# A change to a kernel

A Trainium2 kernel in raw Bass. Each change is traced through the code before it is run; then its result is given, and at the end why.

## The inputs

From the reference program:

~~~python
D_MODEL = 1024
BATCH = 1
SEQ = 1024
DEPTH = 1
CHUNK = 64
A_HEADS = 8
A_KV_HEADS = 2
A_HEAD_DIM = 64
A_GROUP = A_HEADS // A_KV_HEADS
A_WINDOW = 128
A_WIN_CHUNKS = A_WINDOW // CHUNK
A_KEYS = A_WIN_CHUNKS * CHUNK
B_HEADS = 4
B_HEAD_DIM = 128
CONV_WIDTH = 4
PEER_HEADS = 8
N_KEYS = 128
N_EXPERTS = N_KEYS * N_KEYS
PEER_QUERY_DIM = 256
PEER_TOPK = 16
PEER_TOKEN_BLOCK = 128
LN_EPS = 1e-5
NORM_EPS = 1e-6
DN_ALPHA = (2 * DEPTH) ** 0.25
DN_BETA = (8 * DEPTH) ** -0.25
A_Q_W = A_HEADS * A_HEAD_DIM
A_KV_W = A_KV_HEADS * A_HEAD_DIM
B_W = B_HEADS * B_HEAD_DIM
MIX_WIDTH = A_Q_W + B_W
IN_WIDTHS = (A_Q_W, A_KV_W, A_KV_W, 3 * B_W, B_W, B_HEADS, B_HEADS)
IN_PROJ_W = sum(IN_WIDTHS)
IN_SPLITS = tuple(int(s) for s in np.cumsum(IN_WIDTHS)[:-1])
kernel_name = 'hybrid_swa_gdn_peer_deepnorm'
_drawn_inputs = setup_inputs
def setup_inputs(seed: int = 0) -> dict:
    key = jax.random.key(seed)
    ks = jax.random.split(key, 20)
    f32 = jnp.float32
    L = DEPTH
    nrm = jax.random.normal
    x = nrm(ks[0], (BATCH, SEQ, D_MODEL), f32)
    ln_in_g = 1.0 + 0.02 * nrm(ks[1], (D_MODEL,), f32)
    ln_in_b = 0.02 * nrm(ks[2], (D_MODEL,), f32)
    col_scale = np.concatenate([np.ones(A_Q_W + A_KV_W), np.full(A_KV_W, DN_BETA),
                                np.ones(2 * B_W), np.full(B_W, DN_BETA),
                                np.ones(B_W + 2 * B_HEADS)]).astype(np.float32)
    w_in = nrm(ks[3], (L, D_MODEL, IN_PROJ_W), f32) * (D_MODEL ** -0.5) * jnp.asarray(col_scale)
    conv_w = nrm(ks[4], (L, CONV_WIDTH, 3 * B_W), f32) * (CONV_WIDTH ** -0.5)
    a_sinks = nrm(ks[5], (L, A_HEADS), f32)
    b_a_log = jnp.log(jax.random.uniform(ks[6], (L, B_HEADS), f32, minval=1.0, maxval=16.0))
    dt = jnp.exp(jax.random.uniform(ks[7], (L, B_HEADS), f32, minval=math.log(1e-3), maxval=math.log(1e-1)))
    b_dt_bias = dt + jnp.log(-jnp.expm1(-dt))
    b_norm_w = 1.0 + 0.02 * nrm(ks[8], (L, B_HEAD_DIM), f32)
    w_out = nrm(ks[9], (L, MIX_WIDTH, D_MODEL), f32) * (MIX_WIDTH ** -0.5) * DN_BETA
    ln1_g = 1.0 + 0.02 * nrm(ks[10], (L, D_MODEL), f32)
    ln1_b = 0.02 * nrm(ks[11], (L, D_MODEL), f32)
    w_query = nrm(ks[12], (L, D_MODEL, PEER_HEADS * PEER_QUERY_DIM), f32) * (D_MODEL ** -0.5)
    sub_keys = nrm(ks[13], (L, PEER_HEADS, 2, N_KEYS, PEER_QUERY_DIM // 2), f32) * ((PEER_QUERY_DIM // 2) ** -0.5)
    expert_u = nrm(ks[14], (L, N_EXPERTS, D_MODEL), f32) * (D_MODEL ** -0.5)
    expert_v = nrm(ks[15], (L, N_EXPERTS, D_MODEL), f32) * DN_BETA
    ln2_g = 1.0 + 0.02 * nrm(ks[16], (L, D_MODEL), f32)
    ln2_b = 0.02 * nrm(ks[17], (L, D_MODEL), f32)
    return {'x': x, 'ln_in_g': ln_in_g, 'ln_in_b': ln_in_b, 'w_in': w_in, 'conv_w': conv_w,
            'a_sinks': a_sinks, 'b_a_log': b_a_log, 'b_dt_bias': b_dt_bias, 'b_norm_w': b_norm_w,
            'w_out': w_out, 'ln1_g': ln1_g, 'ln1_b': ln1_b, 'w_query': w_query, 'sub_keys': sub_keys,
            'expert_u': expert_u, 'expert_v': expert_v, 'ln2_g': ln2_g, 'ln2_b': ln2_b}
def setup_inputs(seed=0):
    import zlib
    import numpy as np
    out = dict(_drawn_inputs(seed))
    spreads = {}
    factors = {'a_sinks': 4.608, 'b_norm_w': 3.216, 'ln2_g': 2.858, 'ln2_b': 2.874}
    for name, (base, spread) in spreads.items():
        noise = np.random.default_rng([zlib.crc32(name.encode()), seed]).standard_normal(out[name].shape)
        drawn = base * np.exp(spread * noise) if base else spread * noise
        out[name] = __import__('jax').numpy.asarray(drawn.astype(out[name].dtype))
    for name, factor in factors.items():
        out[name] = (out[name] * factor).astype(out[name].dtype)
    return out
~~~

## The kernel

This version passes the check below. Parts that the changes do not touch are left out, as marked.

~~~python
import concourse.bass as bass
from concourse import mybir
from collections import namedtuple
from contextlib import ExitStack
import numpy as np
P = 128
S = 1024
D = 1024
T = S // P
KD = D // P
CHUNK = 64
AH, AKV, AD = 8, 2, 64
BH, BD = 4, 128
# ... lines 14 to 17 left out
NCONV = 3 * BH
NZ = BH
# ... lines 20 to 94 left out
for _name, _n in (("ident", P), ("upto", P), ("after", P), ("decay_mask", P), ("ones", 1), ("chunk_of", 2),
# ... lines 96 to 109 left out
def constant_table():
# ... lines 111 to 116 left out
    put("ident", np.eye(P, dtype=np.float32))
    put("upto", (same & (r[:, None] <= r[None, :])).astype(np.float32))
# ... lines 119 to 140 left out
def build(nc, consts, x, ln_in_g, ln_in_b, w_in, conv_w, a_sinks, b_a_log, b_dt_bias, b_norm_w, w_out,
          ln1_g, ln1_b, w_query, sub_keys, expert_u, expert_v, ln2_g, ln2_b, out):
    fp32, u32 = mybir.dt.float32, mybir.dt.uint32
    ALU, ACT, AX = mybir.AluOpType, mybir.ActivationFunctionType, mybir.AxisListType
    ctx = ExitStack()
    with ctx:
        def sb(name, shape, dt=fp32, c=ctx):
            return c.enter_context(nc.sbuf_tensor(name, shape, dt))
        scope = [ctx]
        def sem(name):
            return scope[0].enter_context(nc.semaphore(name))
        s_dve = sem("s_dve")
        s_act = sem("s_act")
        s_pool = sem("s_pool")
        C = sb("C", [P, NCONST])
        def const(name):
            lo, hi = CONST_COLS[name]
            return C[:, lo:hi]
        ident = const("ident")
        banks = [ctx.enter_context(nc.psum_tensor(f"bank{i}", [P, 1024], fp32)) for i in range(4)]
# ... lines 161 to 163 left out
        gates = sb("gates", [P, 2, T, BH])
# ... lines 165 to 198 left out
        nl = sb("nl", [P, T * BH], c=a)[:, :]
# ... lines 200 to 203 left out
        hb = sb("hb", [P, 2, BH], c=a)
        gt = sb("gt", [P, 6, T * BH], c=a)
# ... lines 206 to 228 left out
        unit_ps = [banks[3][:, 0:512], banks[3][:, 512:1024]]
# ... lines 230 to 259 left out
        def act_first(act, v):
# ... lines 261 to 267 left out
            if c in CONVS:
                i = c - CONVS[0] + (TAPS - 1) * NCONV
                nc.scalar.activation(ybuf[:, u, 0:n], unit_ps[u][:, past:past + n], ACT.Copy,
                                     scale=cw[:, i:i + 1]).then_inc(p_tap0[u], 1)
# ... lines 272 to 276 left out
            else:
# ... lines 278 to 280 left out
                nc.scalar.activation(obuf[:, u, 0:n], ybuf[:, u, 0:n], ACT.Copy, scale=cw[:, NTAP:NTAP + 1]).then_inc(s_act, 1)
# ... lines 282 to 294 left out
        def dve_unit(dve, v):
# ... lines 296 to 302 left out
            for back in range(1, TAPS):
# ... lines 304 to 306 left out
                nc.vector.scalar_tensor_tensor(y, ps, cw[:, i:i + 1], y, ALU.mult, ALU.add).then_inc(s_dve, 1)
# ... lines 308 to 325 left out
        def late_act(act, i, norm_w):
# ... lines 327 to 338 left out
            else:
# ... lines 340 to 342 left out
                nc.scalar.activation(late_obuf[u], late_obuf[u], ACT.Copy, scale=norm_w).then_inc(s_act, 1)
# ... lines 344 to 348 left out
        with nc.Block() as block:
# ... lines 350 to 393 left out
            def _(dve):
# ... lines 395 to 406 left out
                def tile_factor(u):
                    dve.wait_ge(s_root, 1)
                    dve.sem_inc(s_root, -1)
                    nc.vector.tensor_scalar(st[:, u, 15:16], st[:, u, 12:13], st[:, u, 14:15], -1.0,
                                            ALU.mult, ALU.mult).then_inc(s_stats[u], 1)
                def tile_affine(u):
                    dve.wait_ge(s_norm[u], 1)
                    dve.sem_inc(s_norm[u], -1)
                    nc.vector.tensor_tensor(xin[:, u, :], xin[:, u, :], bc[:, 0:D], ALU.mult).then_inc(s_dve, 1)
# ... lines 416 to 437 left out
                tok = banks[2][:, 0:8 * T].rearrange("p (t g h) -> p t g h", g=2, h=BH)
                g4 = lambda i: gt[:, i, :].rearrange("p (t h) -> p t h", h=BH)
                nc.vector.tensor_tensor(g4(0), tok[:, :, 0, :], hb[:, 0, :].unsqueeze(1).to_broadcast([P, T, BH]),
# ... lines 441 to 443 left out
                nc.vector.scalar_tensor_tensor(gt[:, 1, :], gt[:, 0, :], -1.0, gt[:, 0, :], ALU.mult, ALU.min).then_inc(s_dve, 1)
# ... lines 445 to 465 left out
                nc.vector.tensor_tensor(nl, nl, gt[:, 4, :], ALU.mult).then_inc(s_dve, 1)
                dve.wait_ge(s_dve, 1)
                dve.sem_inc(s_dve, -1)
                nc.vector.tensor_tensor(nl, nl, gt[:, 1, :], ALU.mult).then_inc(s_dve, 1)
# ... lines 470 to 474 left out
                nc.vector.tensor_scalar(hb[:, 1, :], hb[:, 1, :], -1.0, None, ALU.mult).then_inc(s_dve, 1)
                dve.wait_ge(s_dve, 1)
                dve.sem_inc(s_dve, -1)
                nc.vector.tensor_tensor(gates[:, 0, :, :], g4(0), hb[:, 1, :].unsqueeze(1).to_broadcast([P, T, BH]),
                                        ALU.mult).then_inc(s_dve, 1)
# ... lines 480 to 484 left out
                nc.vector.reciprocal(gates[:, 1, :, :].rearrange("p t h -> p (t h)"), gt[:, 2, :]).then_inc(s_dve, 1)
# ... lines 486 to 490 left out
            def _(pe):
# ... lines 492 to 494 left out
                nc.tensor.transpose(banks[3][:, 512:512 + NTAP + 1], cwr[:, :], ident[0:NTAP + 1, 0:NTAP + 1]).then_inc(s_cw_ps, 1)
                for i in range(T):
# ... lines 497 to 501 left out
                    for k in range(KD):
                        last = nc.tensor.transpose(banks[u % 2][:, k * P:(k + 1) * P], xin[:, u, k * P:(k + 1) * P], ident)
# ... lines 504 to 509 left out
                for half in range(2):
                    for k in range(KD):
                        last = nc.tensor.matmul(banks[2][0:8, 512 * half:512 * half + 512], wab[:, k, :],
# ... lines 513 to 516 left out
                for t in range(T):
                    last = nc.tensor.transpose(banks[2][:, 8 * t:8 * t + 8], abT[:, t * P:(t + 1) * P], ident[0:8, 0:8])
# ... lines 519 to 521 left out
                for half in range(2):
                    pe.wait_ge(s_tr_free[1 - half], 1)
                    pe.sem_inc(s_tr_free[1 - half], -1)
                    for i in range(8):
                        last = nc.tensor.transpose(banks[1 - half][:, i * P:(i + 1) * P], raw_keys[:, 8 * half + i, :], ident)
# ... lines 527 to 530 left out
            def _(act):
# ... lines 532 to 537 left out
                nc.scalar.copy(cw, banks[3][:, 512:512 + NTAP + 1]).then_inc(s_cw, 1)
                def normalize(u):
                    act.wait_ge(s_stats[u], 1)
                    act.sem_inc(s_stats[u], -1)
                    nc.scalar.activation(xin[:, u, :], xin[:, u, :], ACT.Identity, bias=st[:, u, 15:16],
                                         scale=st[:, u, 14:15]).then_inc(s_norm[u], 1)
                def keep(i):
# ... lines 545 to 548 left out
                    nc.scalar.copy(hT[:, :, i * P:(i + 1) * P],
                                   banks[u % 2][:, :].rearrange("p (k n) -> p k n", n=P)).then_inc(s_act, 1)
# ... lines 551 to 567 left out
                nc.scalar.copy(abT[:, :], banks[2][0:8, :]).then_inc(s_abT, 1)
# ... lines 569 to 571 left out
                nc.scalar.activation(gt[:, 2, :], gt[:, 2, :], ACT.Exp, scale=-1.0).then_inc(s_act, 1)
# ... lines 573 to 575 left out
                nc.scalar.activation(gt[:, 3, :], gt[:, 1, :], ACT.Copy, bias=1.0).then_inc(s_act, 1)
# ... lines 577 to 585 left out
                for half in range(2):
                    act.wait_ge(s_keys_ps, 1)
                    act.sem_inc(s_keys_ps, -1)
                    nc.scalar.copy(turned_keys[:, 8 * half:8 * half + 8, :].rearrange("p a n -> p (a n)"),
                                   banks[1 - half][:, :]).then_inc(s_act, 1)
# ... lines 591 to 612 left out
        ML = view(0, 2, BH, P)
        wo = [view(0, D), view(3584, D)]
        vnew = view(1024, BH, P)
        qk_ch = view(1536, 12, P)
        kdec, kbe, vb = view(3072, BH, P), view(3584, BH, P), view(4096, BH, P)
        sq = view(4608, 8, P)
        wk = view(4608, 2 * BH, P)
        gU, bI = view(5632, BH, P), view(6144, BH, P)
        yT = view(5632, KD, P)
        DT = view(6656, BH, P)
        on = view(6656, BH, P)
        MT, intraT = view(7168, BH, P), view(7680, BH, P)
# ... lines 625 to 642 left out
        X, XT, Pm = (raw[:, CONV0 + 4 * i:CONV0 + 4 * i + 4, :] for i in range(3))
# ... lines 644 to 648 left out
        St = sb("St", [P, BH, P], c=b)
# ... lines 650 to 671 left out
        b0 = banks[0]
        g = [banks[1][:, 0:512], banks[1][:, 512:1024], banks[2][:, 0:512], banks[2][:, 512:1024]]
        acc_ps = banks[3]
        heads = lambda a: a.rearrange("p (h n) -> p h n", h=BH)
        flat = lambda a: a.rearrange("p a n -> p (a n)")
        SS, RS, EG = sml[:, 0:8], sml[:, 8:16], sml[:, 16:32]
        CO = sml[:, 32:52].rearrange("p (c h) -> p c h", h=BH)
        NG4, SO = sml[:, 52:56], sml[:, 56:60]
        e_gc, e_rest, e_last = EG[:, 0:4], EG[:, 4:8], EG[:, 8:16]
        MX, SE, DEN, RD = att[:, 0:8], att[:, 8:16], att[:, 16:24], att[:, 24:32]
        b_raw = sem("b_raw")
        b_raw_free = sem("b_raw_free")
        b_load = sem("b_load")
        b_h1n_free = sem("b_h1n_free")
        b_wo_last = sem("b_wo_last")
        b_wo0 = sem("b_wo0")
        b_wo1 = sem("b_wo1")
        b_wo_free0 = sem("b_wo_free0")
        b_wo_free1 = sem("b_wo_free1")
        b_pre_in = sem("b_pre_in")
        b_pr_free = sem("b_pr_free")
        b_pr_done = sem("b_pr_done")
        b_tok_raw = sem("b_tok_raw")
        b_squared = sem("b_squared")
        b_root_in = sem("b_root_in")
        b_root = sem("b_root")
        b_oroot_in = sem("b_oroot_in")
        b_oroot = sem("b_oroot")
        b_tok_done = sem("b_tok_done")
        b_tokT = sem("b_tokT")
        b_qkch = sem("b_qkch")
        b_gu = sem("b_gu")
        b_gexp = sem("b_gexp")
        b_arg = sem("b_arg")
        b_decayed = sem("b_decayed")
        b_kk = sem("b_kk")
        b_lvM = sem("b_lvM")
        b_lvP0 = sem("b_lvP0")
        b_lvP = sem("b_lvP")
        b_lvPs = sem("b_lvPs")
        b_lvQ = sem("b_lvQ")
        b_lvX = sem("b_lvX")
        b_wk_ps = sem("b_wk_ps")
        b_wk_done = sem("b_wk_done")
        b_vps = sem("b_vps")
        b_vnew = sem("b_vnew")
        b_o_ds = sem("b_o_ds")
        b_o_done = sem("b_o_done")
        b_osq = sem("b_osq")
        b_state = sem("b_state")
        b_on_ready = sem("b_on_ready")
        b_onT_ps = sem("b_onT_ps")
        b_yT_b = sem("b_yT_b")
        b_osq_in = sem("b_osq_in")
        b_sc_ps = sem("b_sc_ps")
        b_sc_s = sem("b_sc_s")
        b_pexp = sem("b_pexp")
# ... lines 729 to 792 left out
        def bc3(a, n=P):
            return a.unsqueeze(2).to_broadcast([a.shape[0], a.shape[1], n])
        def per_head(a):
            return a.unsqueeze(1).to_broadcast([P, BH, P])
# ... lines 797 to 816 left out
        with nc.Block() as block:
# ... lines 818 to 943 left out
            def _(pe):
                def level(l):
# ... lines 946 to 950 left out
                    for h in range(BH):
                        last = nc.tensor.matmul(g[0][:, h * P:(h + 1) * P], ML[:, l % 2, h, :], ident if l == 0 else X[:, h, :],
# ... lines 953 to 959 left out
                    for h in range(BH):
# ... lines 961 to 970 left out
                def turn_probs():
                    pe.wait_ge(b_pexp, 1)
                    pe.sem_inc(b_pexp, -1)
                    for i in range(8):
                        last = nc.tensor.transpose(b0[:, i * P:(i + 1) * P], pr[:, i // 2, (i % 2) * P:(i % 2 + 1) * P], ident)
# ... lines 976 to 984 left out
                def chunk_values(c):
                    lo = 64 * c
                    for h in range(BH):
                        last = nc.tensor.matmul(g[2][lo:lo + 64, h * P:(h + 1) * P], wk[:, BH + h, lo:lo + 64], St[:, h, :],
                                                start=True, stop=True)
                    last.then_inc(b_vps, 1)
                def chunk_output(c):
# ... lines 992 to 994 left out
                    for h in range(BH):
# ... lines 996 to 999 left out
                    for h in range(BH):
                        last = nc.tensor.matmul(g[0][:, h * P:(h + 1) * P], kdec[lo:lo + 64, h, :], vnew[lo:lo + 64, h, :],
# ... lines 1002 to 1015 left out
                def norm_rows(r, s_ready):
                    for i in range(2):
                        for c in range(KD):
                            j = (r + i) * KD + c
                            last = nc.tensor.matmul(banks[1 + i][:, c * P:(c + 1) * P],
                                                    ident[0:4 * KD, j:j + 1].to_broadcast([4 * KD, P]),
                                                    lnr[:, :], start=True, stop=True)
                    last.then_inc(s_ready, 1)
                def queries(q):
                    for i in range(2 * q, 2 * q + 2):
                        o = banks[1 + i // 8][:, (i % 8) * P:(i % 8 + 1) * P]
# ... lines 1027 to 1030 left out
                def sub_scores(half, s_ready):
                    for hp in range(8 * half, 8 * half + 8):
                        last = nc.tensor.matmul(banks[1 + half][:, (hp % 8) * P:(hp % 8 + 1) * P], qT[:, hp, :],
                                                turned_keys[:, hp, :], start=True, stop=True)
                    last.then_inc(s_ready, 1)
                def route(i, from_dram):
                    half, group = i % 2, i // 2
                    o = banks[1 + group // 2][:, 512 * (group % 2):512 * (group % 2) + 512]
                    if from_dram and i == 1:
                        pe.wait_ge(w_in, 16)
                        pe.sem_inc(w_in, -16)
                    for k in range(4 * half, 4 * half + 4):
                        w = w_part if from_dram and k == KD - 1 else wq[:, k, :]
                        last = nc.tensor.matmul(o, h1T[:, k, :], w[:, 512 * group:512 * group + 512], start=k == 0, stop=k == KD - 1)
                    if i in (3, 7):
                        last.then_inc(b_scores, 1)
                def piece(n, t, folded=True):
                    if n == 0:
                        pe.wait_ge(b_raw, 32)
                        pe.sem_inc(b_raw, -32)
                        for i in range(8):
                            nc.tensor.transpose(banks[1][:, i * P:(i + 1) * P], raw[:, CONV0 + i, :], ident)
                        for i in range(4):
                            last = nc.tensor.transpose(g[2][:, i * P:(i + 1) * P], raw[:, CONV0 + 8 + i, :], ident)
                        gate = gates[:, 0, t, :]
                        nc.tensor.matmul(g[3][:, 0:4], const("upto"), gate, start=True, stop=True)
                        nc.tensor.matmul(g[3][:, 4:8], const("after"), gate, start=True, stop=True)
                        for c in range(2):
                            nc.tensor.matmul(g[3][:, 8 + 4 * c:12 + 4 * c], const("chunk_of")[:, c:c + 1].to_broadcast([P, P]), gate,
                                             start=True, stop=True)
# ... lines 1061 to 1075 stand in the diff
                        turn_probs()
                    elif n == 3:
                        pe.wait_ge(b_qkch, 1)
                        pe.sem_inc(b_qkch, -1)
                        for h in range(BH):
                            nc.tensor.matmul(g[0][:, h * P:(h + 1) * P], qk_ch[:, 8 + h, :], qk_ch[:, 8 + h, :], start=True, stop=True)
                            nc.tensor.matmul(g[1][:, h * P:(h + 1) * P], qk_ch[:, 8 + h, :], qk_ch[:, h, :], start=True, stop=True)
                        nc.tensor.matmul(g[2], const("after"), bI, start=True, stop=True).then_inc(b_kk, 1)
                        values(0)
                    elif n == 4:
                        pe.wait_ge(b_pv_read, 1)
                        pe.sem_inc(b_pv_read, -1)
                        scores(1)
                        level(0)
                    elif n == 5:
                        level(1)
                    elif n == 6:
                        level(2)
                        turn_probs()
                    elif n == 7:
                        level(3)
                        values(1)
                    elif n == 8:
                        level(4)
                    elif n == 9:
                        level(5)
                    elif n == 10:
                        pe.wait_ge(b_lvX, 1)
                        pe.sem_inc(b_lvX, -1)
                        for h in range(BH):
                            nc.tensor.matmul(g[0][:, h * P:(h + 1) * P], XT[:, h, :], vb[:, h, :], start=True, stop=True)
                            last = nc.tensor.matmul(g[1][:, h * P:(h + 1) * P], kbe[:, h, :], XT[:, h, :], start=True, stop=True)
# ... lines 1108 to 1110 left out
                        for i in range(4):
                            last = nc.tensor.transpose(b0[:, 512 + i * P:512 + (i + 1) * P], ytok[:, i * P:(i + 1) * P], ident)
# ... lines 1113 to 1129 left out
                    elif n == 16:
                        pe.wait_ge(b_on_ready, 1)
                        pe.sem_inc(b_on_ready, -1)
                        for i in range(4):
                            last = nc.tensor.transpose(g[1][:, i * P:(i + 1) * P], on[:, i, :], ident)
# ... lines 1135 to 1153 left out
                    elif n == 22:
                        pe.wait_ge(b_h1, 1)
                        pe.sem_inc(b_h1, -1)
                        for k in range(KD):
                            last = nc.tensor.transpose(b0[:, k * P:(k + 1) * P], h1n[:, k * P:(k + 1) * P], ident)
# ... lines 1159 to 1178 left out
                    elif n == 48:
                        pe.wait_ge(b_fex, 1)
                        pe.sem_inc(b_fex, -1)
                        nc.tensor.transpose(b0[:, 2 * P:3 * P], flat(lists_for(t).fex), ident).then_inc(b_fexT, 1)
# ... lines 1183 to 1185 left out
                def turn_query(u):
                    hp, half = u // 2, u % 2
                    for i in range(4):
                        last = nc.tensor.transpose(acc_ps[:, i * P:(i + 1) * P], wq[:, 4 * half + i, hp * P:(hp + 1) * P], ident)
# ... lines 1190 to 1201 left out
                def turn_gates():
                    pe.wait_ge(g_w, 1)
                    pe.sem_inc(g_w, -1)
                    nc.tensor.transpose(b0[:, 0:P], gl[:, :], ident).then_inc(g_wT, 1)
                def seed():
# ... lines 1207 to 1209 left out
                    for n in range(2):
                        last = nc.tensor.matmul(acc_ps[:, 512 * n:512 * n + 512], const("ident_a"), h1c[:, 512 * n:512 * n + 512],
# ... lines 1212 to 1316 left out
                boundary_rows()
            @block.scalar
            def _(act):
                def probs(hh):
                    act.wait_ge(b_sc_s, 1)
                    act.sem_inc(b_sc_s, -1)
                    for i in range(4):
                        h = 4 * hh + i
                        nc.scalar.activation(pr[:, i, CHUNK:CHUNK + 192], sc[:, i, :], ACT.Exp, bias=MX[:, h:h + 1],
                                             scale=float(AD) ** -0.5, accum_out=DEN[:, h:h + 1]).then_inc(s_act, 1)
                    act.wait_ge(s_act, 4)
                    act.sem_inc(s_act, -4)
                    act.sem_inc(b_pexp, 1)
                    nc.scalar.activation(SE[:, 4 * hh:4 * hh + 4], SE[:, 4 * hh:4 * hh + 4], ACT.Exp).then_inc(s_act, 1)
                    act.wait_ge(s_act, 1)
                    act.sem_inc(s_act, -1)
                    act.sem_inc(b_exp_s, 1)
                def turned():
                    act.wait_ge(b_prT_ps, 1)
                    act.sem_inc(b_prT_ps, -1)
                    nc.scalar.copy(flat(prT), b0[:, :]).then_inc(b_prT_done, 1)
                def level():
                    act.wait_ge(b_lvP, 1)
                    act.sem_inc(b_lvP, -1)
                    nc.scalar.copy(flat(Pm), g[0]).then_inc(b_lvPs, 1)
                def piece(n, t, folded=True):
# ... lines 1343 to 1358 stand in the diff
                        act.sem_inc(b_tokT, -1)
                        nc.scalar.copy(flat(qk_ch[:, 0:8, :]), banks[1][:, :]).then_inc(s_act, 1)
                        nc.scalar.copy(flat(qk_ch[:, 8:12, :]), g[2]).then_inc(s_act, 1)
                        act.wait_ge(s_act, 2)
                        act.sem_inc(s_act, -2)
                        act.sem_inc(b_qkch, 1)
                        act.wait_ge(b_arg, 1)
                        act.sem_inc(b_arg, -1)
                        nc.scalar.activation(flat(DT), g[3], ACT.Exp).then_inc(b_decayed, 1)
                        turned()
                    elif n == 5:
                        level()
                        probs(1)
                    elif n == 6:
                        level()
                        turned()
                    elif n in (7, 8, 9):
                        level()
                    elif n == 10:
                        act.wait_ge(b_wk_ps, 1)
                        act.sem_inc(b_wk_ps, -1)
                        act.sem_inc(b_wo_free0, 1)
                        act.sem_inc(b_wo_free1, 1)
                        nc.scalar.copy(flat(wk), banks[1][:, :]).then_inc(b_wk_done, 1)
                        act.wait_ge(b_yaT_ps, 1)
                        act.sem_inc(b_yaT_ps, -1)
                        nc.scalar.copy(flat(yT[:, 0:4, :]), b0[:, 512:1024]).then_inc(b_yT_a, 1)
# ... lines 1386 to 1392 stand in the diff
                        nc.scalar.activation(SO, SO, ACT.Sqrt).then_inc(b_oroot, 1)
                    elif n == 20:
                        act.wait_ge(b_lroot_in, 1)
                        act.sem_inc(b_lroot_in, -1)
                        nc.scalar.activation(stb[:, 14:15], stb[:, 14:15], ACT.Sqrt).then_inc(b_lroot, 1)
                    elif n == 21:
                        act.wait_ge(b_norm_in, 1)
                        act.sem_inc(b_norm_in, -1)
                        nc.scalar.activation(pre[:, :], pre[:, :], ACT.Identity, bias=stb[:, 15:16], scale=stb[:, 14:15]).then_inc(b_normed, 1)
                    elif n == 22:
                        act.wait_ge(b_h1T_ps, 1)
                        act.sem_inc(b_h1T_ps, -1)
                        nc.scalar.copy(flat(h1T), b0[:, :]).then_inc(b_h1T, 1)
                    elif n == 26 and not folded:
                        act.wait_ge(b_q_ps, 1)
                        act.sem_inc(b_q_ps, -1)
                        nc.scalar.copy(flat(qT[:, 0:8, :]), banks[1][:, :]).then_inc(b_qT, 1)
                    elif n == 30 and not folded:
                        act.wait_ge(b_q_ps, 1)
                        act.sem_inc(b_q_ps, -1)
                        nc.scalar.copy(flat(qT[:, 8:16, :]), banks[2][:, :]).then_inc(b_qT, 1)
                    elif n == 39:
                        act.wait_ge(b_soft, 1)
                        act.sem_inc(b_soft, -1)
                        best = lists_for(t).best
                        nc.scalar.activation(best, best, ACT.Exp).then_inc(b_exped, 1)
# ... lines 1419 to 1472 left out
                def norm():
                    act.wait_ge(t_norm_in, 1)
                    act.sem_inc(t_norm_in, -1)
                    nc.scalar.activation(pre[:, :], pre[:, :], ACT.Identity, bias=st2[:, 15:16], scale=st2[:, 14:15]).then_inc(t_normed, 1)
# ... lines 1477 to 1574 left out
            def _(dve):
                def soften(hh, t):
                    dve.wait_ge(b_sc_ps, 1)
                    dve.sem_inc(b_sc_ps, -1)
                    for i in range(4):
                        nc.vector.scalar_tensor_tensor(sc[:, i, :], const("dist"), -float(AD) ** 0.5 * 2.0 ** -(4 * hh + i + 1),
                                                       b0[:, 256 * i:256 * i + 192], ALU.mult, ALU.add).then_inc(s_dve, 1)
# ... lines 1582 to 1588 left out
                    nc.vector.reduce_max(mx, sc[:, :, :], AX.X).then_inc(s_dve, 1)
# ... lines 1590 to 1594 left out
                    nc.vector.tensor_scalar(mx, mx, -float(AD) ** -0.5, None, ALU.mult).then_inc(s_dve, 1)
# ... lines 1596 to 1605 left out
                def divide(hh):
# ... lines 1607 to 1617 left out
                    nc.vector.tensor_tensor(ytok[:, 256 * hh:256 * hh + 256].rearrange("p (h d) -> p h d", d=AD),
                                            b0[:, 0:256].rearrange("p (h d) -> p h d", d=AD), bc3(r, AD), ALU.mult).then_inc(s_dve, 1)
                    dve.wait_ge(s_dve, 1)
                    dve.sem_inc(s_dve, -1)
                def mask(l):
                    nc.vector.tensor_tensor(ML[:, l % 2, :, :], MT, per_head(const("level")[:, l * P:(l + 1) * P]), ALU.mult).then_inc(s_dve, 1)
# ... lines 1624 to 1626 left out
                def grow(l):
                    if l == 0:
                        dve.wait_ge(b_lvP0, 1)
                        dve.sem_inc(b_lvP0, -1)
                        nc.vector.tensor_tensor(X, per_head(ident), heads(g[0]), ALU.subtract).then_inc(s_dve, 1)
                        nc.vector.tensor_tensor(XT, per_head(ident), ML[:, 0, :, :], ALU.subtract).then_inc(s_dve, 1)
                        dve.wait_ge(s_dve, 2)
                        dve.sem_inc(s_dve, -2)
                    else:
                        dve.wait_ge(b_lvQ, 1)
                        dve.sem_inc(b_lvQ, -1)
                        nc.vector.tensor_tensor(XT, XT, heads(g[2]), ALU.subtract).then_inc(s_dve, 1)
                        if l < 5:
                            nc.vector.tensor_tensor(X, X, heads(g[1]), ALU.subtract).then_inc(s_dve, 1)
# ... lines 1641 to 1643 left out
                def new_values(c):
# ... lines 1645 to 1647 left out
                    nc.vector.tensor_tensor(vnew[lo:lo + 64, :, :], wk[lo:lo + 64, 0:BH, :], heads(g[2])[lo:lo + 64],
                                            ALU.subtract).then_inc(b_vnew, 1)
                def new_state(c):
                    nc.vector.tensor_tensor(St[:, :, :], St[:, :, :], bc3(e_last[:, 4 * c:4 * c + 4]), ALU.mult).then_inc(s_dve, 1)
                    dve.wait_ge(s_dve, 1)
                    dve.sem_inc(s_dve, -1)
                    nc.vector.tensor_tensor(St[:, :, :], St[:, :, :], heads(g[0]), ALU.add).then_inc(s_dve, 1)
# ... lines 1655 to 1664 left out
                    nc.vector.tensor_scalar(st[:, 14:15], st[:, 13:14], LN_EPS, None, ALU.add).then_inc(s_dve, 1)
                    dve.wait_ge(s_dve, 1)
                    dve.sem_inc(s_dve, -1)
                    dve.sem_inc(s_root_in, 1)
                def norm_factors(st, s_root, s_norm_in):
                    dve.wait_ge(s_root, 1)
                    dve.sem_inc(s_root, -1)
                    nc.vector.reciprocal(st[:, 14:15], st[:, 14:15]).then_inc(s_dve, 1)
                    dve.wait_ge(s_dve, 1)
                    dve.sem_inc(s_dve, -1)
                    nc.vector.tensor_scalar(st[:, 15:16], st[:, 12:13], st[:, 14:15], -1.0, ALU.mult, ALU.mult).then_inc(s_dve, 1)
                    dve.wait_ge(s_dve, 1)
                    dve.sem_inc(s_dve, -1)
                    dve.sem_inc(s_norm_in, 1)
                def find(h0, h1, values, order, ids):
                    for h in range(h0, h1):
                        nc.vector.max_index(ids[:, h, 0:8], order[:, h, 0:8], values(h)).then_inc(s_dve, 1)
                    dve.wait_ge(s_dve, h1 - h0)
                    dve.sem_inc(s_dve, -(h1 - h0))
                    for h in range(h0, h1):
                        nc.vector.match_replace(values(h), order[:, h, 0:8], values(h), LEAST).then_inc(s_dve, 1)
                    dve.wait_ge(s_dve, h1 - h0)
                    dve.sem_inc(s_dve, -(h1 - h0))
                score = lambda hp: banks[1 + hp // 8][:, (hp % 8) * P:(hp % 8 + 1) * P]
                def piece(n, t):
# ... lines 1690 to 1707 stand in the diff
                        dve.sem_inc(b_root_in, 1)
                        dve.wait_ge(b_pr_free, 1)
                        dve.sem_inc(b_pr_free, -1)
                        pad()
                        soften(0, t)
                    elif n == 2:
                        dve.wait_ge(b_root, 1)
                        dve.sem_inc(b_root, -1)
                        dve.wait_ge(b_gexp, 1)
                        dve.sem_inc(b_gexp, -1)
                        nc.vector.reciprocal(RS, RS).then_inc(s_dve, 1)
                        dve.wait_ge(s_dve, 1)
                        dve.sem_inc(s_dve, -1)
                        nc.vector.tensor_scalar(CO[:, 0, :], RS[:, 0:4], float(BD) ** -0.5, None, ALU.mult).then_inc(s_dve, 1)
                        nc.vector.tensor_copy(CO[:, 2, :], RS[:, 4:8]).then_inc(s_dve, 1)
                        nc.vector.tensor_tensor(CO[:, 3, :], RS[:, 4:8], e_rest, ALU.mult).then_inc(s_dve, 1)
                        nc.vector.tensor_tensor(CO[:, 4, :], RS[:, 4:8], e_gc, ALU.mult).then_inc(s_dve, 1)
                        dve.wait_ge(s_dve, 4)
                        dve.sem_inc(s_dve, -4)
                        nc.vector.tensor_tensor(CO[:, 1, :], CO[:, 0, :], e_gc, ALU.mult).then_inc(s_dve, 1)
                        nc.vector.tensor_tensor(CO[:, 4, :], CO[:, 4, :], beta, ALU.mult).then_inc(s_dve, 1)
                        dve.wait_ge(s_dve, 2)
                        dve.sem_inc(s_dve, -2)
# ... lines 1731 to 1739 stand in the diff
                        dve.sem_inc(b_pv_read, 1)
                        pad()
                        dve.wait_ge(b_decayed, 1)
                        dve.sem_inc(b_decayed, -1)
                        dve.wait_ge(b_kk, 1)
                        dve.sem_inc(b_kk, -1)
                        nc.vector.tensor_tensor(MT, DT, heads(g[2]), ALU.mult).then_inc(s_dve, 1)
                        dve.wait_ge(s_dve, 1)
                        dve.sem_inc(s_dve, -1)
                        nc.vector.tensor_tensor(MT, MT, heads(g[0]), ALU.mult).then_inc(s_dve, 1)
                        dve.wait_ge(s_dve, 1)
                        dve.sem_inc(s_dve, -1)
                        nc.vector.tensor_tensor(intraT, DT, heads(g[1]), ALU.mult).then_inc(s_dve, 1)
                        dve.wait_ge(s_dve, 1)
                        dve.sem_inc(s_dve, -1)
                        mask(0)
                        mask(1)
                    elif n == 5:
                        grow(0)
                        soften(1, t)
                    elif n in (6, 7, 8, 9):
                        grow(n - 5)
                        mask(n - 4)
                    elif n == 10:
                        grow(5)
                        divide(1)
                        dve.sem_inc(b_ya, 1)
                        dve.sem_inc(b_pr_done, 1)
                    elif n == 11:
                        new_values(0)
                    elif n == 12:
                        dve.wait_ge(b_o_ds, 1)
                        dve.sem_inc(b_o_ds, -1)
                        new_state(0)
                        dve.sem_inc(b_state, 1)
                    elif n == 13:
                        new_values(1)
                    elif n == 14:
                        dve.wait_ge(b_o_ds, 1)
                        dve.sem_inc(b_o_ds, -1)
                        dve.sem_inc(b_osq_in, 1)
                        if streamed(t):
                            dve.sem_inc(w_free, 1)
                        new_state(1)
                        nc.vector.tensor_copy(vtok[:, 1, :], vtok[:, 0, :]).then_inc(s_dve, 1)
# ... lines 1785 to 1795 stand in the diff
                        dve.sem_inc(b_oroot_in, 1)
                    elif n == 16:
                        dve.wait_ge(b_oroot, 1)
                        dve.sem_inc(b_oroot, -1)
                        nc.vector.reciprocal(SO, SO).then_inc(s_dve, 1)
                        dve.wait_ge(s_dve, 1)
                        dve.sem_inc(s_dve, -1)
                        nc.vector.tensor_tensor(on, heads(g[3]), bc3(SO), ALU.mult).then_inc(b_on_ready, 1)
                    elif n == 17:
                        dve.wait_ge(b_onT_ps, 1)
                        dve.sem_inc(b_onT_ps, -1)
                        nc.vector.tensor_tensor(yT[:, 4:8, :], zt, heads(g[1]), ALU.mult).then_inc(s_dve, 1)
                        dve.wait_ge(s_dve, 1)
                        dve.sem_inc(s_dve, -1)
                        dve.sem_inc(b_yT_b, 1)
                        dve.sem_inc(b_raw_free, 1)
                        dve.sem_inc(b_o_done, 1)
                    elif n == 20:
                        dve.wait_ge(b_mix_ps, 1)
                        dve.sem_inc(b_mix_ps, -1)
                        dve.wait_ge(b_pre_in, 16)
                        dve.sem_inc(b_pre_in, -16)
                        nc.vector.scalar_tensor_tensor(pre[:, :], pre[:, :], ALPHA, b0[:, :], ALU.mult, ALU.add).then_inc(s_dve, 1)
                        dve.wait_ge(s_dve, 1)
                        dve.sem_inc(s_dve, -1)
                        statistics(pre, stb, b_lroot_in)
                    elif n == 21:
                        norm_factors(stb, b_lroot, b_norm_in)
                    elif n == 22:
# ... lines 1825 to 1828 left out
                        nc.vector.tensor_tensor(pre[:, :], pre[:, :], banks[1][:, :], ALU.mult).then_inc(s_dve, 1)
                        dve.wait_ge(s_dve, 1)
                        dve.sem_inc(s_dve, -1)
                        nc.vector.tensor_tensor(h1n[:, :], pre[:, :], banks[2][:, :], ALU.add).then_inc(s_dve, 1)
# ... lines 1833 to 1865 left out
                    elif n == 37:
                        nc.vector.tensor_copy(ftop.rearrange("p h q k -> p (h q k)"), flat(itop)).then_inc(s_dve, 1)
                        dve.wait_ge(s_dve, 1)
                        dve.sem_inc(s_dve, -1)
                        nc.vector.tensor_scalar(ftop[:, :, 0, :], ftop[:, :, 0, :], float(NK), None, ALU.mult).then_inc(s_dve, 1)
# ... lines 1871 to 1906 left out
                    elif 40 <= n <= 47:
                        h = n - 40
                        halves = ((0, NFIRST, const("iota_first"), eq_first, first), (8, NCAND, const("iota50"), eq, cid))
# ... lines 1910 to 1915 left out
                        for rank, width, places, hits, ids in halves:
                            nc.vector.tensor_tensor(hits, hits, ids[:, h, :].unsqueeze(1).to_broadcast([P, 8, width]),
                                                    ALU.mult).then_inc(s_dve, 1)
                        dve.wait_ge(s_dve, 2)
                        dve.sem_inc(s_dve, -2)
                        for rank, width, places, hits, ids in halves:
                            nc.vector.reduce_sum(fex[:, h, rank:rank + 8], hits, AX.X).then_inc(s_dve, 1)
# ... lines 1923 to 1926 left out
                    elif n == 48:
                        dve.wait_ge(g_indexfree, 1)
                        dve.sem_inc(g_indexfree, -1)
                        nc.vector.tensor_copy(eidx_n[:, :], flat(fex)).then_inc(s_dve, 1)
                        dve.wait_ge(b_exped, 1)
                        dve.sem_inc(b_exped, -1)
                        nc.vector.reduce_sum(den[:, 0, :], best, AX.X).then_inc(s_dve, 1)
# ... lines 1934 to 1938 left out
                        nc.vector.tensor_tensor(egate_n[:, :].rearrange("p (h k) -> p h k", h=PH), best,
                                                den[:, 1, :].unsqueeze(2).to_broadcast([P, PH, TOPK]), ALU.mult).then_inc(s_dve, 1)
# ... lines 1941 to 1950 left out
                def dot(t, c, rows=h1c[:, :]):
                    dve.wait_ge(g_u[c % NU], u_arrived(t, c))
                    ins = nc.vector.tensor_tensor_reduce(out=U[:, c % NU, :], in0=U[:, c % NU, :], in1=rows, scale=1.0,
                                                         scalar=0.0, op0=ALU.mult, op1=ALU.add, accum_out=dots[:, 0, c:c + 1])
# ... lines 1955 to 1958 left out
                def dot_halves(t, c, rows):
                    dve.wait_ge(g_u[c % NU], u_arrived(t, c))
                    for half in range(2):
                        lo = D // 2 * half
                        ins = nc.vector.tensor_tensor_reduce(out=U[:, c % NU, lo:lo + D // 2], in0=U[:, c % NU, lo:lo + D // 2],
                                                             in1=rows[:, lo:lo + D // 2], scale=1.0, scalar=0.0, op0=ALU.mult,
                                                             op1=ALU.add, accum_out=dots[:, half, c:c + 1])
# ... lines 1966 to 1985 left out
                def scale_gates():
                    dve.wait_ge(g_gelu, 1)
                    dve.sem_inc(g_gelu, -1)
                    nc.vector.tensor_tensor(gl[:, :], gl[:, :], egate[:, :], ALU.mult).then_inc(s_dve, 1)
# ... lines 1990 to 1995 left out
                def norm():
# ... lines 1997 to 2000 left out
                    nc.vector.tensor_tensor(pre[:, :], pre[:, :], banks[1][:, :], ALU.mult).then_inc(s_dve, 1)
                    dve.wait_ge(s_dve, 1)
                    dve.sem_inc(s_dve, -1)
                    nc.vector.tensor_tensor(pre[:, :], pre[:, :], banks[2][:, :], ALU.add).then_inc(s_dve, 1)
# ... lines 2005 to 2040 left out
                nc.vector.tensor_scalar(sink[:, 1, :], sink[:, 0, :], float(AD) ** 0.5, None, ALU.mult).then_inc(s_dve, 1)
# ... lines 2042 to 2102 left out
~~~

## The check

Each version is built for the chip and then run in the instruction-level simulator with its race detector on. The run must end, and the outputs must be finite and agree with the reference within bounds. A version can fail by a data race, a semaphore race, a deadlock, NaN or inf, wrong values, a read of memory that it has not written, or a refusal by the build. The simulator fills memory that was never written with NaN and refuses most reads of bytes that still belong to an earlier tile.

## Change 1, to the kernel above

~~~diff
--- before.py
+++ after.py
@@ -1061,15 +1061,15 @@
                         nc.tensor.transpose(g[3][:, 128:256], raw[:, AV, :], ident).then_inc(b_tok_raw, 1)
                         scores(0)
                     elif n == 2:
-                        pe.wait_ge(b_tok_done, 1)
-                        pe.sem_inc(b_tok_done, -1)
+                        pe.wait_ge(b_tok_done, 2)
+                        pe.sem_inc(b_tok_done, -2)
                         for i in range(8):
                             nc.tensor.transpose(banks[1][:, i * P:(i + 1) * P], qk_tok[:, i, :], ident)
                         for i in range(4):
                             last = nc.tensor.transpose(g[2][:, i * P:(i + 1) * P], qk_tok[:, 8 + i, :], ident)
                         last.then_inc(b_tokT, 1)
-                        pe.wait_ge(b_gu, 1)
-                        pe.sem_inc(b_gu, -1)
+                        pe.wait_ge(b_gu, 2)
+                        pe.sem_inc(b_gu, -2)
                         nc.tensor.matmul(g[3], const("ones").to_broadcast([P, P]), gU, start=True, stop=False)
                         nc.tensor.matmul(g[3], const("upto"), bc3(NG4), start=False, stop=False)
                         nc.tensor.matmul(g[3], ident, per_head(const("decay_mask")), start=False, stop=True).then_inc(b_arg, 1)
@@ -1343,16 +1343,31 @@
                     if n == 0:
                         act.wait_ge(b_tok_raw, 1)
                         act.sem_inc(b_tok_raw, -1)
-                        nc.scalar.activation(flat(sq), banks[1][:, :], ACT.Square).then_inc(b_squared, 1)
+                        for i in range(8):
+                            nc.scalar.activation(sq[:, i, :], banks[1][:, i * P:(i + 1) * P], ACT.Square,
+                                                 accum_out=SS[:, i:i + 1]).then_inc(b_squared, 1)
                         nc.scalar.activation(EG, g[3][:, 0:16], ACT.Exp).then_inc(s_act, 1)
                         nc.scalar.copy(vtok[:, 0, :], g[3][:, 128:256]).then_inc(s_act, 1)
                         act.wait_ge(s_act, 2)
                         act.sem_inc(s_act, -2)
                         act.sem_inc(b_gexp, 1)
+                        for h in range(BH):
+                            nc.scalar.activation(gU[:, h, :], const("upto"), ACT.Copy,
+                                                 scale=gates[:, 0, t, h:h + 1]).then_inc(s_act, 1)
+                            nc.scalar.activation(bI[:, h, :], ident, ACT.Copy, scale=gates[:, 1, t, h:h + 1]).then_inc(s_act, 1)
+                        act.wait_ge(s_act, 2 * BH)
+                        act.sem_inc(s_act, -2 * BH)
+                        act.sem_inc(b_gu, 1)
                     elif n == 1:
                         act.wait_ge(b_root_in, 1)
                         act.sem_inc(b_root_in, -1)
                         nc.scalar.activation(RS, SS, ACT.Sqrt).then_inc(b_root, 1)
+                        for h in range(BH):
+                            nc.scalar.activation(vb[:, h, :], g[2][:, h * P:(h + 1) * P], ACT.Copy,
+                                                 scale=gates[:, 1, t, h:h + 1]).then_inc(s_act, 1)
+                        act.wait_ge(s_act, BH)
+                        act.sem_inc(s_act, -BH)
+                        act.sem_inc(b_tok_done, 1)
                         probs(0)
                     elif n == 2:
                         act.wait_ge(b_tokT, 1)
@@ -1386,7 +1401,9 @@
                     elif n == 14:
                         act.wait_ge(b_osq_in, 1)
                         act.sem_inc(b_osq_in, -1)
-                        nc.scalar.activation(flat(on), g[3], ACT.Square).then_inc(b_osq, 1)
+                        for h in range(BH):
+                            nc.scalar.activation(on[:, h, :], g[3][:, h * P:(h + 1) * P], ACT.Square,
+                                                 accum_out=SO[:, h:h + 1]).then_inc(b_osq, 1)
                     elif n == 15:
                         act.wait_ge(b_oroot_in, 1)
                         act.sem_inc(b_oroot_in, -1)
@@ -1690,18 +1707,10 @@
                     beta = gates[:, 1, t, :]
                     top, itop, ftop, cand, cid, best, ibest, fbest, fex, den, eq, first, eq_first = lists_for(t)
                     if n == 0:
-                        nc.vector.tensor_tensor(gU, per_head(const("upto")), bc3(gates[:, 0, t, :]), ALU.mult).then_inc(s_dve, 1)
-                        nc.vector.tensor_tensor(bI, per_head(ident), bc3(beta), ALU.mult).then_inc(s_dve, 1)
-                        nc.vector.tensor_scalar(NG4, gates[:, 0, t, :], -1.0, None, ALU.mult).then_inc(s_dve, 1)
-                        dve.wait_ge(s_dve, 3)
-                        dve.sem_inc(s_dve, -3)
-                        dve.sem_inc(b_gu, 1)
+                        nc.vector.tensor_scalar(NG4, gates[:, 0, t, :], -1.0, None, ALU.mult).then_inc(b_gu, 1)
                     elif n == 1:
-                        dve.wait_ge(b_squared, 1)
-                        dve.sem_inc(b_squared, -1)
-                        nc.vector.reduce_sum(SS, sq, AX.X).then_inc(s_dve, 1)
-                        dve.wait_ge(s_dve, 1)
-                        dve.sem_inc(s_dve, -1)
+                        dve.wait_ge(b_squared, 8)
+                        dve.sem_inc(b_squared, -8)
                         nc.vector.tensor_scalar(SS, SS, NORM_EPS, None, ALU.add).then_inc(s_dve, 1)
                         dve.wait_ge(s_dve, 1)
                         dve.sem_inc(s_dve, -1)
@@ -1731,9 +1740,8 @@
                         for dst, src, i in ((qk_tok[:, 0:4, :], g[0], 0), (qk_tok[:, 4:8, :], g[0], 1), (qk_tok[:, 8:12, :], g[1], 2),
                                             (kdec, g[1], 3), (kbe, g[1], 4)):
                             nc.vector.tensor_tensor(dst, heads(src), bc3(CO[:, i, :]), ALU.mult).then_inc(s_dve, 1)
-                        nc.vector.tensor_tensor(vb, heads(g[2]), bc3(beta), ALU.mult).then_inc(s_dve, 1)
-                        dve.wait_ge(s_dve, 6)
-                        dve.sem_inc(s_dve, -6)
+                        dve.wait_ge(s_dve, 5)
+                        dve.sem_inc(s_dve, -5)
                         dve.sem_inc(b_tok_done, 1)
                     elif n == 4:
                         divide(0)
@@ -1785,11 +1793,8 @@
                         dve.wait_ge(s_dve, 1)
                         dve.sem_inc(s_dve, -1)
                     elif n == 15:
-                        dve.wait_ge(b_osq, 1)
-                        dve.sem_inc(b_osq, -1)
-                        nc.vector.reduce_sum(SO, on, AX.X).then_inc(s_dve, 1)
-                        dve.wait_ge(s_dve, 1)
-                        dve.sem_inc(s_dve, -1)
+                        dve.wait_ge(b_osq, BH)
+                        dve.sem_inc(b_osq, -BH)
                         nc.vector.tensor_scalar(SO, SO, 1.0 / BD, NORM_EPS, ALU.mult, ALU.add).then_inc(s_dve, 1)
                         dve.wait_ge(s_dve, 1)
                         dve.sem_inc(s_dve, -1)
~~~

### Trace

1. The hunks in order.
 - PE n==2: `b_tok_done` and `b_gu` are each waited at 2 and lowered by 2.
 - ACT n==0: one Square over `banks[1]` becomes eight, with `accum_out=SS[:, i:i+1]`, each raising `b_squared`. Eight Copy activations fill `gU` and `bI`, counted on `s_act`, then raise `b_gu`.
 - ACT n==1: four Copy activations fill `vb` from `g[2]`, then raise `b_tok_done`.
 - ACT n==14: four Squares of `g[3]` into `on`, accumulating into `SO`, each raising `b_osq`.
 - DVE n==0: only `NG4` remains, raising `b_gu`. DVE n==1: `b_squared` waited at 8, no reduction.
 - DVE n==2: `vb` removed, `s_dve` count 6 becomes 5. DVE n==15: `b_osq` waited at BH = 4, no reduction.

2. `b_gu`: are two increments collected each tile? DVE gives one at `NG4` completion and ACT gives one after `act.wait_ge(s_act, 2 * BH)`. PE sees 0, then 1 in either order, then 2, and lowers to 0. Could tile 1's increment arrive before tile 0's wait is spent? ACT at n==2 passes `act.wait_ge(b_arg, 1)`, raised by a PE matmul after the decrement. DVE at n==4 passes `b_decayed`, raised after `b_arg`. Both engines are therefore past tile 0's decrement before their next n==0. The same holds for a middle tile and the last.

3. `b_tok_done`: ACT gives one at n==1 and DVE one at n==2. PE waits 2. ACT's next increment comes after `b_tokT`, which PE raises after the decrement; DVE's next comes after `b_kk`, later still. No stray increment can meet the wait.

4. `b_squared`: i = 0..7 gives 8 completions; DVE waits 8 and subtracts 8. The next tile's Squares follow ACT's `b_root_in` wait, which DVE raises after the subtraction. `b_osq`: h = 0..3 gives 4, `BH` is 4, and the next round follows `b_oroot_in`. Both balance.

5. `s_act` on ACT n==0: EG and vtok give 2, waited and removed; then h = 0..3 with two instructions each gives 8, waited and removed. On n==1 `vb` gives 4, waited and removed before `probs(0)`, whose own `act.wait_ge(s_act, 4)` therefore starts from 0. DVE n==2 now issues three `qk_tok` slices, `kdec` and `kbe`: 5, matching the wait.

6. Does any new wait close a cycle? ACT n==0 needs only `b_tok_raw` from PE n==0. ACT n==1 needs `b_root_in`, which DVE raises after `b_squared` = 8, already issued in n==0. The `vb` writes need no further wait. `probs(0)` needs `b_sc_s` from `soften(0, t)`, which needs `b_sc_ps` of PE's `scores(0)`, ahead of PE's n==2 waits. DVE n==2 needs `b_root` and `b_gexp`, both issued by ACT before `probs(0)`. No cycle.

7. `SS`: is it written before DVE's in-place `NORM_EPS` add? All eight columns 0..7 are covered by the eight `accum_out` targets, each summing 128 elements of one head half, as `reduce_sum(SS, sq, AX.X)` did. DVE waits for 8, so every column has landed. In the next tile ACT overwrites `SS` after its Sqrt read: DVE waited `b_root` in n==2 and raised `b_tok_done`, PE then raised `b_tokT`, and ACT waited on that. Ordered. An accumulator output sums fp32 results along the free dimension, per the Trainium skill's page on activation tables. Whether it starts from zero is a separate question: `probs` already reuses `DEN[:, h:h+1]` each tile in the same form, and its printed lines show no clear of it; lines 1582 to 1617 are partly left out. A per-instruction sum is the reading the printed code supports.

8. `SO`: columns 0..3 are written by four Squares of `g[3]`. The previous tile's last read is DVE n==16 `bc3(SO)`; ACT n==14 first waits `b_osq_in`, raised by DVE at n==14, after n==16 of the previous tile, whose completion PE sees through `b_on_ready` and returns by `b_onT_ps`. `on` is then overwritten by DVE n==16 after `b_osq` = 4 and `b_oroot`, so the write after write is ordered.

9. `vb` from `g[2]`: PE writes v into `g[2]` at n==0 ahead of the transpose that raises `b_tok_raw`. The Trainium skill's page on the tensor engine states that matmuls complete in program order, so ACT's `b_tok_raw` wait covers `g[2]`. PE next writes `g[2]` at n==2, after `b_tok_done` = 2, which includes ACT's increment given after `s_act` reached 4. Does DVE touch that bank then? Its `vb` read is gone; `soften` reads `b0`, and n==2 reads `g[0]` and `g[1]`. Each `g[i]` is 512 fp32, one 2 KiB bank, so ACT and DVE use different banks.

10. `vb` reuse: columns 4096..4608, inside `wo[1]` = 3584..4608. Tile t's PE reads of `vb` precede `b_wk_ps`, and ACT waits on that before raising `b_wo_free1`. Tile t+1's ACT write follows `b_lroot_in`, raised by DVE after `b_mix_ps`, so the projection reads of `wo[1]` are over. PE's read of `vb` at n==10 lies behind `b_tok_done` = 2.

11. `gU`, `bI`: columns 5632..6656, shared with `yT`. DVE used to write these, now ACT does. Could ACT write while PE still reads tile t's `yT`? ACT n==20 waits `b_lroot_in`, which follows `b_mix_ps`; it is before the next n==0. DVE's own `yT[:, 4:8, :]` writes at n==17 are ordered by the same chain. PE's reads of tile t's `gU` and `bI` end before `b_arg` and `b_kk`, and `yT[:, 0:4, :]` is filled later by ACT after `b_wk_ps`, which follows both, and `yT[:, 4:8, :]` by DVE at n==17 after `b_onT_ps`, later still. Further views in lines 625 to 642 are left out; no printed line puts another buffer there.

12. PSUM reuse under the changed counts: PE rewrites `banks[1]` at n==2. ACT's eight Square reads are finished through `b_squared` = 8, then DVE, then `b_tok_done`. `g[3]` is rewritten after `b_gu` = 2, and ACT raised its part after `s_act` showed EG and vtok done.

13. Operand legality and values. `gates[:, 0, t, h:h+1]` is [128, 1] fp32 in SBUF, used as scale as `cw[:, i:i + 1]` is. Gates were written in the first Block, before this one. Outputs are [128, 128] fp32; `const("upto")` and `ident` are [128, 128]. `gU[:, h, :]` = upto × gate h, `bI` = ident × beta h and `vb` = v × beta h reproduce the removed products. `CO[:, 4, :]` still takes beta on DVE. Only `NG4` is left for DVE to deliver, and its increment fires on its completion.

14. Weighing: every changed count balances, each moved write is waited for under the right total, and no cycle forms. The riskiest new access is ACT writing `gU`/`bI` over `yT`, closed by `act.wait_ge(b_lroot_in, 1)` behind DVE's `dve.wait_ge(b_mix_ps, 1)`. The residue is overlays in the omitted lines. The forecast is that the version passes.

Verdict before the run: it passes the check (chance of passing: 87 in 100).

### Result

The version passed the check. It also gave the right result on a Trainium2 chip.

## Why change 1 passed

A near version failed with a data race:

~~~text
PsumBankConflict: PSUM bank conflict (core 0): Activation READ(bank1) and the earlier DVE READ(bank1) both use PSUM bank 3, partitions 0-31, and nothing orders them: the earlier instruction is DVE instruction #142 and engine Activation is only synchronized with DVE instructions through #138.
Prior Instruction I-14022 : DVE TensorTensor out=[dt.float32@arena_set+3072:[[8192, 128], [1, 512]]] in=[dt.float32@bank1_set+512:[[1024, 128], [1, 512]], dt.float32@sml_set+44:[[64, 128], [1, 4], [0, 128]]] op=AluOpType.mult  update:S[s_dve]++1
[cut]
~~~

From that version to this one (the hunks that bear on the fault; one other is left out):

~~~diff
--- before.py
+++ after.py
@@ -1364,16 +1363,12 @@
                         act.sem_inc(b_root_in, -1)
                         nc.scalar.activation(RS, SS, ACT.Sqrt).then_inc(b_root, 1)
+                        for h in range(BH):
+                            nc.scalar.activation(vb[:, h, :], g[2][:, h * P:(h + 1) * P], ACT.Copy,
+                                                 scale=gates[:, 1, t, h:h + 1]).then_inc(s_act, 1)
+                        act.wait_ge(s_act, BH)
+                        act.sem_inc(s_act, -BH)
+                        act.sem_inc(b_tok_done, 1)
                         probs(0)
                     elif n == 2:
-                        act.wait_ge(b_coef, 1)
-                        act.sem_inc(b_coef, -1)
-                        for h in range(BH):
-                            nc.scalar.activation(kbe[:, h, :], g[1][:, h * P:(h + 1) * P], ACT.Copy,
-                                                 scale=CO[:, 4, h:h + 1]).then_inc(s_act, 1)
-                            nc.scalar.activation(vb[:, h, :], g[2][:, h * P:(h + 1) * P], ACT.Copy,
-                                                 scale=gates[:, 1, t, h:h + 1]).then_inc(s_act, 1)
-                        act.wait_ge(s_act, 2 * BH)
-                        act.sem_inc(s_act, -2 * BH)
-                        act.sem_inc(b_tok_done, 1)
                         act.wait_ge(b_tokT, 1)
                         act.sem_inc(b_tokT, -1)
@@ -1743,10 +1738,9 @@
                         dve.wait_ge(s_dve, 2)
                         dve.sem_inc(s_dve, -2)
-                        dve.sem_inc(b_coef, 1)
                         for dst, src, i in ((qk_tok[:, 0:4, :], g[0], 0), (qk_tok[:, 4:8, :], g[0], 1), (qk_tok[:, 8:12, :], g[1], 2),
-                                            (kdec, g[1], 3)):
+                                            (kdec, g[1], 3), (kbe, g[1], 4)):
                             nc.vector.tensor_tensor(dst, heads(src), bc3(CO[:, i, :]), ALU.mult).then_inc(s_dve, 1)
-                        dve.wait_ge(s_dve, 4)
-                        dve.sem_inc(s_dve, -4)
+                        dve.wait_ge(s_dve, 5)
+                        dve.sem_inc(s_dve, -5)
                         dve.sem_inc(b_tok_done, 1)
                     elif n == 4:
~~~

The easiest break is two engines reading one PSUM bank. In the near version `dve.sem_inc(b_coef, 1)` came before DVE's four products, so ACT was let loose on `kbe[:, h, :], g[1][:, h * P:(h + 1) * P]` while DVE could still read `g[1]`.

The message agrees. Its DVE TensorTensor reads `bank1_set+512`, which is `g[1]`, and `sml_set+44`, which is `CO[:, 3, :]`; it writes `arena_set+3072`, which is `kdec`. ACT was ordered only through #138, and #142 is four instructions later. The ACT side is not quoted, but is very likely the `kbe` copy: the later `banks[1]` copy waits for `b_tokT`.

Here `(kbe, g[1], 4)` stays on DVE, so all `g[1]` reads between ACT's Squares and PE's rewrite of that bank are in one queue. The only PSUM read moved to ACT is `vb` from `g[2]`, at n==1, a bank DVE does not read between PE's write and rewrite of it. ACT's own earlier reads of `banks[1]` are finished before DVE starts, by `dve.wait_ge(b_squared, 8)`. PE rewrites both banks only after `pe.wait_ge(b_tok_done, 2)`.

The rule is the PSUM page's: two engines may not use one bank and quadrant at once, reads against reads included. The message applies it.

The trace in hindsight. The forecast was right. Step 9 decided it: DVE's `vb` read is gone, and ACT on `g[2]` meets DVE on `g[0]` and `g[1]` in different banks, the point the near version broke. Steps 2 to 5 balance the counts.

Step 7 is false in "each summing 128 elements of one head half": BD is 128, so each of the eight columns sums a whole q or k head.

Step 7 also guessed that `accum_out` starts fresh for each instruction; the pass settles that for the simulator and the chip run agrees. Steps 10 and 11 rested on left-out lines for the raising of `b_wk_ps` and `b_mix_ps` and for other overlays; the race-free run settles those doubts for this version.

To carry over. When work on a PSUM operand moves from DVE to ACT, list which engine reads each bank between its write and its rewrite: a bank wholly handed over needs only the producer and release waits, but one split between engines that use the same quadrant needs a wait even where both only read.
